# A change to a kernel

A Trainium2 kernel in Tile. Each change is traced through the code before it is run; then its result is given, and at the end why.

## The inputs

From the reference program:

~~~python
D_MODEL = 1024
BATCH = 1
SEQ = 1024
DEPTH = 1
DEC_BATCH = 1
DEC_SEQ = 1024
PAST_LEN = 128
N_MEM = 256
DA_HEADS = 4
DA_DH = D_MODEL // 16
DA_DV = 2 * DA_DH
DA_W = DA_HEADS * DA_DV
CV_W = D_MODEL // 4
CONV_K = 3
MX_HEADS = 4
MX_DH = D_MODEL // 16
MX_W = MX_HEADS * MX_DH
MIX_W = DA_W + CV_W + MX_W
QK_W = 2 * DA_HEADS * DA_DH
SPLITS = (QK_W, QK_W, DA_W, DA_W, CV_W, CV_W, CV_W, CV_W, MX_W, MX_W)
IN_W = sum(SPLITS)
ROPE_THETA = 500000.0
ROT_DIM = DA_DH // 4
Q_BLOCK = 128
ALPHA = (2 * DEPTH) ** 0.25
BETA = (8 * DEPTH) ** -0.25
LN_EPS = 1e-5
kernel_name = "hybrid_diffattn_shortconv_memxattn_encoder"
_first_inputs = setup_inputs
_narrow_inputs = setup_inputs
~~~

The reference program's inputs, by name, type and shape:

~~~text
x_prompt: float32 [1, 1024, 1024]
x_sample: float32 [1, 1024, 1024]
mem_prompt: float32 [1, 256, 1024]
mem_sample: float32 [1, 256, 1024]
in_ln_g: float32 [1024]
in_ln_b: float32 [1024]
w_in: float32 [1, 1024, 3584]
w_mem_kv: float32 [1, 1024, 512]
lam_q1: float32 [1, 64]
lam_k1: float32 [1, 64]
lam_q2: float32 [1, 64]
lam_k2: float32 [1, 64]
subln_g: float32 [1, 128]
conv_w: float32 [1, 3, 256]
w_o: float32 [1, 1024, 1024]
ln_g: float32 [1, 1024]
ln_b: float32 [1, 1024]
~~~

## The kernel

This version passes the check below. Parts that the changes do not touch are left out, as marked.

~~~python
import heapq
import math
from contextlib import ExitStack
import numpy as np
import concourse.bass as bass
import concourse.tile as tile
from concourse import mybir
from concourse.masks import make_identity
from concourse._compat import with_exitstack
F32 = mybir.dt.float32
F32R = mybir.dt.float32r
AF = mybir.ActivationFunctionType
ALU = mybir.AluOpType
AX = mybir.AxisListType
PSUM = bass.MemoryType.PSUM
DRAM = bass.MemoryType.DRAM
P = 128
D = 1024
S = 1024
HS = 512
KB = D // P
H = 4
DH = 64
NMEM = 256
ROT = 16
THETA = 500000.0
ALPHA = 2.0 ** 0.25
EPS = 1e-5
LAM_INIT = 0.8 - 0.6 * math.exp(0.0)
QSCALE = DH ** -0.5
Q0, K0, V0, G0 = 0, 512, 1024, 1536
CB, CC, CH, CG = 2048, 2304, 2560, 2816
QM, GM = 3072, 3328
MKV = 3584
LAG = 2200
FD = 800
MD = 800
SETS = (("A", 1), ("B", 1), ("N", 6), ("V", 4), ("G", 4), ("CB", 2), ("CC", 2), ("CH", 2), ("CG", 2),
        ("QM", 2), ("GM", 2), ("MK", 2), ("MV", 2))
TILE = {}
for _n, _c in SETS:
    for _j in range(_c):
        TILE[_n, _j] = len(TILE)
NT = len(TILE)
def column_order():
    hc = np.arange(8)[:, None] * DH
    tiles = []
    for off in (0, ROT // 2):
        x = (hc + off + np.arange(ROT // 2)[None, :]).reshape(-1)
        tiles.append(np.concatenate([Q0 + x, K0 + x]))
    rest = (hc + ROT + np.arange(DH - ROT)[None, :]).reshape(-1)
    tiles.extend(np.concatenate([Q0 + rest, K0 + rest]).reshape(6, P))
    for base, n in ((V0, 4), (G0, 4), (CB, 2), (CC, 2), (CH, 2), (CG, 2), (QM, 2), (GM, 2), (MKV, 4)):
        for j in range(n):
            tiles.append(base + j * P + np.arange(P))
    return np.concatenate(tiles)
def rope_tables():
    inv = (np.float32(THETA) ** (-np.arange(0, ROT, 2, dtype=np.float32) / np.float32(ROT))).astype(np.float32)
    ang = np.arange(S, dtype=np.float32)[:, None] * inv[None, :]
    out = np.zeros((2, P, 2, HS), np.float32)
    for i, f in enumerate((np.cos, np.sin)):
        t = f(ang).astype(np.float32).T
        full = np.tile(t, (16, 1))
        full[:64] *= np.float32(QSCALE)
        out[0, :, i] = full[:, :HS]
        out[1, :, i] = full[:, HS:]
    return out
class Flow:
    def __init__(self):
        self.t, self.n, self.due = 0.0, 0, []
    def pe(self, ns):
        self.t += ns
        while self.due and self.due[0][0] <= self.t:
            heapq.heappop(self.due)[2]()
    def after(self, ns, fn):
        done = []
        def once():
            if not done:
                done.append(True)
                fn()
        self.n += 1
        heapq.heappush(self.due, (self.t + ns, self.n, once))
        return once
    def flush(self):
        while self.due:
            self.t = max(self.t, self.due[0][0])
            heapq.heappop(self.due)[2]()
@with_exitstack
def encoder(ctx, tc, x0, x1, xt1, memt, wt, wo, cols, lam4, rope, ln_rows, y0, y1):
    nc = tc.nc
    X, Y = (x0, x1), (y0, y1)
    fl = Flow()
    after = fl.after
    ctx.enter_context(tc.manual_schedule())
    pool = ctx.enter_context(tc.tile_pool(name="sb", bufs=1))
    dram = ctx.enter_context(tc.tile_pool(name="dr", bufs=1, space=DRAM))
    psS = ctx.enter_context(tc.tile_pool(name="psS", bufs=2, space=PSUM))
    psF = ctx.enter_context(tc.tile_pool(name="psF", bufs=1, space=PSUM))
    psT = ctx.enter_context(tc.tile_pool(name="psT", bufs=1, space=PSUM))
    psO = ctx.enter_context(tc.tile_pool(name="psO", bufs=1, space=PSUM))
    BUFS = dict(wraw=2, wh=2, wl=2, raw=2, kst=3, qraw=2, qd=3, vh=2, vl=2, e0=8, e1=1, tr=2, th=2, tl=2,
                ev=4, gt=2, og=2, sq=1, rb=1, xt=2, r0=4, cu=1, cy=1, small=16)
    def sb(shape, dt, tag, name):
        return pool.tile(shape, dt, tag=tag, name=name, bufs=BUFS.get(tag, 1))
    dma = nc.sync.dma_start
    V, G, A, T = nc.vector, nc.gpsimd, nc.scalar, nc.tensor
    def hi_of(out, x, scale=1.0):
        G.tensor_scalar(out, x, scale, 1.0, op0=ALU.mult, op1=ALU.mult)
    def lo_of(out, x, hi, eng=None):
        (eng or V).tensor_tensor(out, x, hi.bitcast(F32), op=ALU.subtract)
    def flat(t, offset, ap):
        return bass.AP(tensor=t.tensor, offset=t.offset + offset, ap=ap)
    const = {}
    def constants():
        ident = const["ident"] = pool.tile([P, P], F32, name="ident")
        make_identity(nc, ident)
        ones = const["ones"] = pool.tile([P, 1], F32, name="ones")
        G.memset(ones, 1.0)
        mhalf = const["mhalf"] = pool.tile([P, 8], F32, name="mhalf")
        G.memset(mhalf, -0.5)
        ccol = const["ccol"] = pool.tile([P, 32], F32, name="ccol")
        dma(ccol, cols)
        lamt = const["lamt"] = sb([P, 4, DH], F32, "rb", "lamt")
        dma(lamt, flat(lam4, 0, [[0, P], [DH, 4], [1, DH]]))
    def small_constants():
        ccol, lamt = const["ccol"], const["lamt"]
        gain = const["gain"] = pool.tile([P, 1], F32, name="gain")
        V.tensor_scalar(gain, ccol[:, 22:23], 0.5 * (1.0 - LAM_INIT), None, op0=ALU.mult)
        cwh = const["cwh"] = pool.tile([P, 2, 3], F32, name="cwh")
        V.tensor_scalar(cwh, ccol[:, 16:22].rearrange("p (j k) -> p j k", j=2), 0.5, None, op0=ALU.mult)
        lpr = sb([P, 2, DH], F32, "sq", "lpr")
        V.tensor_tensor(lpr[:, 0], lamt[:, 0], lamt[:, 1], op=ALU.mult)
        V.tensor_tensor(lpr[:, 1], lamt[:, 2], lamt[:, 3], op=ALU.mult)
        ls = pool.tile([P, 2], F32, name="ls")
        V.reduce_sum(ls, lpr, axis=AX.X)
        le = pool.tile([P, 2], F32, name="le")
        A.activation(le, ls, AF.Exp)
        lam = pool.tile([P, 1], F32, name="lam")
        V.tensor_scalar(lam, le[:, 0:1], le[:, 1:2], LAM_INIT, op0=ALU.subtract, op1=ALU.add)
        lamneg = const["lamneg"] = pool.tile([P, 1], F32, name="lamneg")
        V.tensor_scalar(lamneg, lam, -1.0, None, op0=ALU.mult)
    def dt_(shape, name):
        return dram.tile(shape, F32, name=name)
    qk_d = [dt_([16, DH, S], f"qk{g}") for g in range(2)]
    g_d = [dt_([H, P, S], f"gate{g}") for g in range(2)]
    qm_d = [dt_([2, P, S], f"qm{g}") for g in range(2)]
    gm_d = [dt_([2, P, S], f"gm{g}") for g in range(2)]
    km_d = dt_([2, P, 2 * NMEM], "km")
    vm_d = dt_([4, P, NMEM], "vm")
    mix_d = [[dt_([KB, P, HS], f"mix{g}_{i}") for i in range(2)] for g in range(2)]
    st_d = dt_([2, S], "st")
    stats = [pool.tile([P, 8, 2], F32, name=f"st{g}") for g in range(2)]
    hT = {}
    def new_hT(half):
        for k in range(KB):
            for n in "hl":
                hT[n, k, half] = sb([P, HS], F32R, f"{n}{k}_{half}", f"hT{n}{k}_{half}")
    def row_stats(g, t, xt):
        st = stats[g]
        bs = sb([P, 2, 6], F32, "small", "bs")
        for j in range(2):
            V.bn_stats(bs[:, j, :], xt[:, j * HS:(j + 1) * HS])
        mv = sb([P, 2], F32, "small", "mv")
        V.bn_aggr(mv, bs)
        ve = sb([P, 1], F32, "small", "ve")
        V.tensor_scalar(ve, mv[:, 1:2], EPS, None, op0=ALU.add)
        V.tensor_scalar(st[:, t, 0:1], mv[:, 0:1], -1.0, None, op0=ALU.mult)
        G.tensor_tensor(st[:, t, 1:2], ve, const["mhalf"][:, 0:1], op=ALU.pow)
    xs = []
    def load_x(t):
        xs.append(sb([P, D], F32, ("kst", "kst", "kst", "qd", "qd", "qd", "cu", "cy")[t], "x"))
        dma(xs[t], X[0][t * P:(t + 1) * P, :])
    def norm_tile(t):
        st = stats[0]
        V.tensor_scalar(xs[t], xs[t], st[:, t, 0:1], st[:, t, 1:2], op0=ALU.add, op1=ALU.mult)
    def norm_transpose(half, kb):
        gcol, bcol = const["ccol"][:, 0:8], const["ccol"][:, 8:16]
        pt = psS.tile([P, S], F32, tag="s", name="pt")[:, 0:HS]
        for i in range(4):
            T.transpose(pt[:, i * P:(i + 1) * P], xs[4 * half + i][:, kb * P:(kb + 1) * P], const["ident"])
        hf = sb([P, HS], F32, "xt", "hf")
        A.activation(hf, pt, AF.Identity, bias=bcol[:, kb:kb + 1], scale=gcol[:, kb:kb + 1])
        hi_of(hT["h", kb, half], hf)
        lo_of(hT["l", kb, half], hf, hT["h", kb, half])
        fl.pe(440)
    def stats_step(t):
        x = sb([P, D], F32, "cu" if t % 2 else "cy", "xs")
        dma(x, X[1][t * P:(t + 1) * P, :])
        def run():
            row_stats(1, t, x)
            if t == 7:
                for i in range(2):
                    after(2000, lambda i=i: dma(flat(st_d, i * S, [[1, P], [P, 8]]), stats[1][:, :, i]))
        after(5000, run)
    def second_norm(half, gap):
        gcol, bcol = const["ccol"][:, 0:8], const["ccol"][:, 8:16]
        rows = sb([P, 2, HS], F32, "cu" if half else "cy", "strow")
        dma(rows, flat(st_d, half * HS, [[0, P], [S, 2], [1, HS]]))
        new_hT(half)
        c = slice(half * HS, half * HS + HS)
        def step(kb):
            x = sb([P, HS], F32, "xt", "xt")
            dma(x, xt1[kb * P:(kb + 1) * P, c])
            hi, lo = hT["h", kb, half], hT["l", kb, half]
            after(2300, lambda: V.tensor_tensor(x, x, rows[:, 0], op=ALU.add))
            after(3000, lambda: V.tensor_tensor(x, x, rows[:, 1], op=ALU.mult))
            after(4100, lambda: A.activation(x, x, AF.Identity, bias=bcol[:, kb:kb + 1], scale=gcol[:, kb:kb + 1]))
            after(4800, lambda: hi_of(hi, x))
            after(5400, lambda: lo_of(lo, x, hi))
        for kb in range(KB):
            after(kb * gap, lambda kb=kb: step(kb))
    raws, split = {}, {}
    def weights_load(key):
        if key not in raws:
            raw = sb([P, D], F32, "wraw", "wraw")
            dma(raw, wt[TILE[key]])
            raws[key] = raw
    def weights_split(key, eng=None):
        if key not in split:
            weights_load(key)
            raw = raws.pop(key)
            wh = sb([P, D], F32R, "wh", "wh")
            wl = sb([P, D], F32R, "wl", "wl")
            hi_of(wh, raw)
            if eng is V:
                after(1500, lambda: lo_of(wl, raw, wh, V))
            else:
                lo_of(wl, raw, wh, G)
            split[key] = wh, wl
    class Fillers:
        def __init__(self, items):
            self.items = items
            self.i = self.k = self.bank = 0
            self.tiles = [(it[0], it[1]) if it[0] not in ("do", "out") else None for it in items]
        def done(self):
            return self.i >= len(self.items)
        def ahead(self, i):
            out = []
            for key in self.tiles[i:]:
                if key is not None and (not out or out[-1] != key):
                    out.append(key)
                if len(out) == 3:
                    break
            return out
        def step(self):
            while not self.done() and self.items[self.i][0] == "do":
                self.items[self.i][1]()
                self.i += 1
            if self.done():
                return False
            name, j, g, half = self.items[self.i]
            if name == "out":
                outs[8 * g + j].passes(half, self.k)
                self.k += 1
                if self.k == KB:
                    self.i += 1
                    self.k = 0
                return True
            key = (name, j)
            if self.k == 0:
                keys = self.ahead(self.i)
                for old in [o for o in split if o not in keys[:2]]:
                    del split[old]
                weights_split(key)
                self.keys = keys
                self.ps = self.next_bank(f"p{name}")
            wh, wl = split[key]
            kb, ps = self.k, self.ps
            k = slice(kb * P, (kb + 1) * P)
            if name in ("MK", "MV"):
                hh, hl = memh[kb][:, 0], memh[kb][:, 1]
            else:
                hh, hl = hT["h", kb, half], hT["l", kb, half]
            T.matmul(ps, wh[:, k], hh, start=kb == 0, stop=False)
            T.matmul(ps, wh[:, k], hl, start=False, stop=False)
            T.matmul(ps, wl[:, k], hh, start=False, stop=kb == KB - 1)
            self.k += 1
            if self.k == 1:
                if len(self.keys) > 1:
                    weights_split(self.keys[1], None if self.tiles[self.i] == self.tiles[self.i - 1] or self.i < n_first else V)
                if len(self.keys) > 2:
                    weights_load(self.keys[2])
            if self.k == KB:
                self.i += 1
                self.k = 0
                EVAC[name](ps, j, g, half)
            fl.pe(650)
            return True
        def next_bank(self, name):
            self.bank ^= 1
            return psF.tile([P, HS], F32, tag=f"f{self.bank}", name=name)
        def side_bank(self, shape, name):
            return psF.tile(shape, F32, tag=f"f{self.bank ^ 1}", name=name)
        def left(self):
            return sum(KB for it in self.items[self.i:] if it[0] != "do") - self.k
    def store(dst, src, ns=1500):
        after(ns, lambda: dma(dst, src))
    rot = {}
    def evac_a(ps, j, g, half):
        cs = sb([P, 2, HS], F32, "raw", "cs")
        dma(cs, rope[half])
        t = [sb([P, HS], F32, "ev", f"rt{i}") for i in range(2)]
        V.tensor_tensor(t[0], ps, cs[:, 0], op=ALU.mult)
        V.tensor_tensor(t[1], ps, cs[:, 1], op=ALU.mult)
        rot["a"] = cs, t
    def evac_b(ps, j, g, half):
        cs, t = rot["a"]
        u = [sb([P, HS], F32, "ev", f"ru{i}") for i in range(2)]
        V.tensor_tensor(u[0], ps, cs[:, 1], op=ALU.mult)
        V.tensor_tensor(u[1], ps, cs[:, 0], op=ALU.mult)
        def join():
            G.tensor_tensor(t[0], t[0], u[0], op=ALU.subtract)
            G.tensor_tensor(t[1], u[1], t[1], op=ALU.add)
            for i in range(2):
                store(qk_d[g][:, 48 + 8 * i:56 + 8 * i, half * HS:half * HS + HS], t[i], 2500)
        after(1500, join)
    def evac_n(ps, j, g, half):
        s = sb([P, HS], F32, "ev", "qks")
        A.activation(s, ps, AF.Copy, scale=QSCALE if j < 3 else 1.0)
        r, i = 0, j // 3
        while r < P:
            n, o = divmod((j % 3) * P + r, 48)
            cnt = min(48 - o, P - r)
            store(qk_d[g][8 * i + n, o:o + cnt, half * HS:half * HS + HS], s[r:r + cnt, :])
            r += cnt
# ... lines 326 to 332 left out
        def turn():
            pt = fillers.side_bank([P, 4, P], "pvt")
            for i in range(4):
                T.transpose(pt[:, i, :], s[:, i * P:(i + 1) * P], const["ident"])
            vt = sb([P, 4, P], F32, "ev", "vt")
            A.activation(vt, pt, AF.Copy)
            after(1500, lambda: hi_of(vh, vt))
            after(3000, lambda: lo_of(vl, vt, vh))
            fl.pe(440)
        extra.append((fl.t + 3000, turn))
    def silu2(out, ps):
        th = sb([P, HS], F32, "ev", "tanh")
        A.activation(th, ps, AF.Tanh, scale=0.5)
        V.scalar_tensor_tensor(out, th, 1.0, ps, op0=ALU.add, op1=ALU.mult)
    def evac_gate(dst):
        def go(ps, j, g, half):
            s = sb([P, HS], F32, "ev", "gs")
            silu2(s, ps)
            store(dst[g][j, :, half * HS:half * HS + HS], s, 2500)
        return go
    def evac_qm(ps, j, g, half):
        s = sb([P, HS], F32, "ev", "qms")
        A.activation(s, ps, AF.Copy, scale=QSCALE)
        store(qm_d[g][j, :, half * HS:half * HS + HS], s)
    cv = {}
    def evac_cc(ps, j, g, half):
        s = sb([P, HS], F32, "ev", "ccs")
        A.activation(s, ps, AF.Copy)
        cv["c", half] = s
# ... lines 362 to 377 left out
    def evac_cb(ps, j, g, half):
        y = cv["y"][:, half * HS:half * HS + HS]
        V.tensor_tensor(y, ps, y, op=ALU.mult)
    def evac_cg(ps, j, g, half):
        s2 = sb([P, HS], F32, "ev", "s2")
        silu2(s2, ps)
        y = cv["y"]
        def join():
            G.tensor_tensor(s2, s2, y[:, half * HS:half * HS + HS], op=ALU.mult)
            store(mix_d[g][half][4 + j], s2, 2000)
        after(2000, join)
    memh = []
    def load_mem(kb):
        raw = sb([P, HS], F32, ("th", "tl", "og", "gt")[kb % 4], "mraw")
        dma(raw, memt[kb])
        memh.append([sb([P, 2, HS], F32R, "e0", "memh"), raw])
    def split_mem(kb):
        t, raw = memh[kb]
        A.activation(t[:, 0], raw, AF.Copy)
        lo_of(t[:, 1], raw, t[:, 0])
        memh[kb] = t
    def evac_mk(ps, j, g, half):
        s = sb([P, HS], F32, "ev", "mks")
        A.activation(s, ps, AF.Copy)
        store(km_d[j], s)
    def evac_mv(ps, j, g, half):
        s = sb([P, HS], F32, "ev", "mvs")
        A.activation(s, ps, AF.Copy)
        def turn():
            pt = fillers.side_bank([P, 4, P], "pmt")
            for i in range(4):
                T.transpose(pt[:, i, :], s[:, i * P:(i + 1) * P], const["ident"])
            o = sb([P, 4, P], F32, "ev", "mvo")
            A.activation(o, pt, AF.Copy)
            fl.pe(440)
            store(vm_d.rearrange("t p c -> p t c")[:, :, j * P:(j + 1) * P], o)
        extra.append((fl.t + 2000, turn))
    EVAC = dict(A=evac_a, B=evac_b, N=evac_n, V=evac_v, G=evac_gate(g_d), CB=evac_cb, CC=evac_cc, CH=evac_ch,
                CG=evac_cg, QM=evac_qm, GM=evac_gate(gm_d), MK=evac_mk, MV=evac_mv)
    extra = []
    def run_extra(force=False):
        while extra and (force or 3 <= fillers.k):
            due = min(extra, key=lambda x: x[0])
            if not force and due[0] > fl.t:
                return
            extra.remove(due)
            due[1]()
    class Job:
        def __init__(self, g, h, half):
            self.g, self.h, self.half = g, h, half
            self.mem = h is None
            self.t = {}
            self.tiles, self.qd, self.k, self.late, self.fresh = [], {}, None, [], []
# ... lines 431 to 433 left out
                self.kraw = sb([P, 4, NMEM], F32, "raw", "kmraw")
# ... lines 435 to 437 left out
                self.vraw = sb([P, 2, NMEM], F32, "raw", "vmraw")
# ... lines 439 to 442 left out
                    raw = sb([P, S], F32, "raw", "kraw")
# ... lines 444 to 467 left out
        def load_q(self, i):
            if self.mem:
                raw = sb([P, 4, P], F32, "qraw", "qmraw")
                for r in range(2):
                    dma(raw[r * DH:(r + 1) * DH],
                        flat(qm_d[self.g], self.half * HS + i * P, [[S, DH], [DH * S, 4], [1, P]]))
            else:
                raw = sb([P, HS], F32, "qraw", "qraw")
                dma(raw, flat(qk_d[self.g], (2 * self.h + i) * DH * S + self.half * HS, [[0, 2], [S, DH], [1, HS]]))
            self.qd[i] = raw
        def split_q(self, i):
            raw = self.qd[i]
            qd = sb([P, 2] + list(raw.shape[1:]), F32R, "qd", "qd")
            hi_of(qd[:, 0], raw)
            self.fresh.append(after(LAG, lambda: lo_of(qd[:, 1], raw, qd[:, 0], V if self.mem else G)))
            self.qd[i] = qd
        def load_gates(self):
            self.gt = []
            for p in range(2 if self.mem else 1):
                gt = sb([P, HS], F32, "gt", "gt")
                src = gm_d[self.g][p] if self.mem else g_d[self.g][self.h]
                dma(gt, src[:, self.half * HS:self.half * HS + HS])
                self.gt.append(gt)
        def score(self, qt, c):
            ps = psS.tile([P, S], F32, tag="s", name="ps")
            while self.fresh:
                self.fresh.pop(0)()
            if self.mem:
# ... lines 496 to 501 left out
                e = sb([P, S], F32, "e0", "em")
# ... lines 503 to 507 left out
                def norm(h):
                    if h == 0:
                        V.reciprocal(r, sm)
                    s = slice(h * NMEM, (h + 1) * NMEM)
                    G.tensor_scalar(e[:, s], e[:, s], r[:, h:h + 1], 1.0, op0=ALU.mult, op1=ALU.mult)
# ... lines 513 to 515 left out
                fl.pe(900)
                return
            if c == 0 and qt == 0:
                self.r0 = sb([P, 4], F32, "r0", "r0")
# ... lines 520 to 529 left out
            ec = sb([P, S], F32, f"e{c}", f"e{c}")
            A.activation(ec, ps, AF.Exp, bias=mx[:, c:c + 1], accum_out=sm[:, c:c + 1])
            self.e.append(ec)
            if c == 1:
                e = self.e
                r = sb([P, 2], F32, "small", "r")
                def combine():
                    st = sb([P, 1], F32, "small", "ssum")
                    V.reciprocal(r, sm)
                    V.tensor_scalar(st, sm[:, 0:1], r[:, 1:2], const["lamneg"], op0=ALU.mult, op1=ALU.mult)
                    V.tensor_copy(self.r0[:, qt:qt + 1], r[:, 0:1])
                    V.scalar_tensor_tensor(e[0], e[1], st, e[0], op0=ALU.mult, op1=ALU.add)
                self.late.append(after(2500, combine))
                self.tiles.append(e[0])
            fl.pe(860)
        def turn(self, u):
            while self.late:
                self.late.pop(0)()
            pt = psT.tile([P, HS], F32, tag="t", name="pt")
            for i in range(4):
                T.transpose(pt[:, i * P:(i + 1) * P], self.tiles[i][:, u * P:(u + 1) * P], const["ident"])
            tr = sb([P, HS], F32, "tr", "tr")
            A.activation(tr, pt, AF.Copy)
            th = sb([P, HS], F32R, "th", "th")
            tl = sb([P, HS], F32R, "tl", "tl")
            self.t[u] = th, tl
            def halves():
                hi_of(th, tr)
                self.t[u] = th, tl, after(900, lambda: lo_of(tl, tr, th))
            self.t[u] = th, tl, after(1400, halves)
            fl.pe(440)
        def av(self, u):
            while len(self.t[u]) > 2:
                th, tl, fn = self.t[u]
                self.t[u] = th, tl
                fn()
            th, tl = self.t.pop(u)
            if self.mem:
                h, kb = u // 2, u % 2
                if kb == 0:
                    self.po = psO.tile([P, HS], F32, tag="o", name="po")
                v = self.k[1][:, kb * 4 + h].rearrange("p s d -> p (s d)")
                T.matmul(self.po, v, th, start=kb == 0, stop=False)
                T.matmul(self.po, v, tl, start=False, stop=kb == 1)
                if kb == 1:
                    self.end_mem(h)
                fl.pe(432)
            else:
                if u == 0:
                    self.po = psO.tile([P, HS], F32, tag="o", name="po")
                vh, vl = vhl[self.g, self.h]
                T.matmul(self.po, vh[:, u, :], th, start=u == 0, stop=False)
                T.matmul(self.po, vl[:, u, :], th, start=False, stop=False)
                T.matmul(self.po, vh[:, u, :], tl, start=False, stop=u == 7)
                fl.pe(648)
                if u == 7:
                    self.end_head()
        def end_mem(self, h):
            po, p, r0 = self.po, h // 2, (h % 2) * DH
            bot = sb([DH, HS], F32, "sq", "bot")
            A.activation(bot, po[DH:P, :], AF.Copy)
            if h % 2 == 0:
                self.og = sb([P, HS], F32, "og", "ogm")
            og = self.og
            V.tensor_tensor(og[r0:r0 + DH, :], po[0:DH, :], bot, op=ALU.add)
            if h % 2 == 1:
                gt = self.gt[p]
                V.scalar_tensor_tensor(og, og, 0.5, gt, op0=ALU.mult, op1=ALU.mult)
                store(mix_d[self.g][self.half][6 + p], og)
        def end_head(self):
            po = self.po
            self.sq = sb([P, HS], F32, "sq", "sq")
            A.activation(self.sq, po, AF.Square)
            self.og = sb([P, HS], F32, "og", "og")
            V.scalar_tensor_tensor(self.og, po, const["gain"], self.gt[0], op0=ALU.mult, op1=ALU.mult)
            extra.append((fl.t + 5000, self.rms))
        def rms(self):
# ... lines 607 to 614 left out
            G.tensor_tensor(ms, ms, const["mhalf"][:, 0:4], op=ALU.pow)
            G.tensor_tensor(rs, ms, r0, op=ALU.mult)
            g, h, half, og = self.g, self.h, self.half, self.og
            rd = dram.tile([4, P], F32, name=f"rd{g}_{h}_{half}")
            rb = sb([P, HS], F32, "rb", "rb")
            def back():
                dma(rd.rearrange("i p -> p i"), rs)
                dma(rb, flat(rd, 0, [[0, P], [1, HS]]))
            after(1500, back)
            def fin():
                G.tensor_tensor(og, og, rb, op=ALU.mult)
                store(mix_d[g][half][h], og)
            after(8000, fin)
            fl.pe(100)
    def job_steps(job, before, nxt):
        prev, prev2 = before
        out = []
        def add(*fns):
            out.append([f for f in fns if f])
        def pf(fn, *a):
            return lambda: fn(*a)
        def av(j, u):
            return pf(j.av, u) if j else None
        def tu(u):
            return pf(prev.turn, u) if prev else None
        new_head = nxt and not (nxt.g == job.g and nxt.h == job.h)
        for s in range(4):
            if job.mem:
                sc = [[pf(job.score, s, 0)], []]
                if s < 3:
                    sc[0].append(pf(job.split_q, s + 1))
                    if s < 2:
                        sc[0].append(pf(job.load_q, s + 2))
            else:
                sc = [[pf(job.score, s, c)] for c in range(2)]
            if s == 1:
                if prev:
                    sc[0].append(prev.load_gates)
                if nxt and new_head:
                    sc[0].append(nxt.load_keys)
            if s == 2 and nxt:
                sc[1].append(pf(nxt.load_q, 0))
                sc[1].append(pf(nxt.load_q, 1))
                if new_head:
                    sc[1].append(pf(nxt.split_keys, 0))
            if s == 3 and nxt:
                sc[0].append(pf(nxt.split_q, 0))
                if new_head:
                    sc[1].append(pf(nxt.split_keys, 1))
                else:
                    sc[1].append(lambda: setattr(nxt, "k", job.k))
                if not nxt.mem:
                    sc[1].append(pf(nxt.split_q, 1))
            for i in range(2):
                u = 2 * s + i
                add(*sc[i])
                add(av(prev2, 6 + i) if s == 0 else av(prev, u - 2), tu(u))
        return [x for x in out if x]
    def run(steps, until):
        total = fillers.left() - sum(KB for it in fillers.items[until:] if it[0] != "do")
        done = 0
        for n, step in enumerate(steps):
            for fn in step:
                fn()
            while done < total * (n + 1) // len(steps):
                fillers.step()
                done += 1
                run_extra()
    W = {}
    def load_wo(n, gap):
        def step(kb):
            raw = sb([P, HS], F32, "ev" if n else "xt", "woraw")
            dma(raw, wo[kb * P:(kb + 1) * P, n * HS:(n + 1) * HS])
            wh = sb([P, HS], F32R, f"h{kb}_{n}", f"woh{kb}_{n}")
            wl = sb([P, HS], F32R, f"l{kb}_{n}", f"wol{kb}_{n}")
            W[kb, n] = wh, wl
            def split():
                hi_of(wh, raw)
                after(1200, lambda: lo_of(wl, raw, wh))
            after(2500, split)
        for kb in range(KB):
            after(kb * gap, lambda kb=kb: step(kb))
    W["rows"] = []
    def load_rows():
        i = len(W["rows"])
        for tag in ("wh", "wl"):
            r = sb([P, D], F32, tag, f"lnrow{i}")
            dma(r, flat(ln_rows, len(W["rows"]) * D, [[0, P], [1, D]]))
            W["rows"].append(r)
    class Out:
        def __init__(self, g, t):
            self.g, self.t = g, t
        def load(self):
            g, t = self.g, self.t
            self.mr = sb([P, KB, P], F32, "wraw", "mraw")
            dma(self.mr, mix_d[g][t // 4].rearrange("k p c -> p k c")[:, :, (t % 4) * P:(t % 4 + 1) * P])
            self.xt = sb([P, D], F32, ("raw", "raw", "cu", "cy", "e1", "kst", "e0", "e0")[t] if g == 0 else "e0", "xr")
            dma(self.xt, X[g][t * P:(t + 1) * P, :])
        def prepare(self):
            tags = ("e1", "kst") if (self.g, self.t) == (0, 1) else ("vh", "vl")
            self.mh = sb([P, KB, P], F32R, tags[0], "mixh")
            A.activation(self.mh, self.mr, AF.Copy)
            self.ml = sb([P, KB, P], F32R, tags[1], "mixl")
            self.late = after(1500, lambda: lo_of(self.ml, self.mr, self.mh))
        def residual(self):
            xt, st = self.xt, stats[self.g]
            ag, ab = W["rows"][0:2]
            A.activation(xt, xt, AF.Identity, bias=W["shift", self.g][:, self.t:self.t + 1], scale=st[:, self.t, 1:2])
            after(1000, lambda: V.tensor_tensor(xt, xt, ag, op=ALU.mult))
            for n in range(2):
                c = slice(n * HS, n * HS + HS)
                after(2200 + 2000 * n, lambda c=c: G.tensor_tensor(xt[:, c], xt[:, c], ab[:, c], op=ALU.add))
# ... lines 727 to 742 left out
        def finish(self):
# ... lines 744 to 747 left out
            G.tensor_scalar(ve, mv[:, 1:2], 1.0, EPS, op0=ALU.mult, op1=ALU.add)
            G.tensor_tensor(ve, ve, const["mhalf"][:, 0:1], op=ALU.pow)
            y = self.xt
            def centre(c):
                V.scalar_tensor_tensor(y[:, c], y[:, c], mv[:, 0:1], lg[:, c], op0=ALU.subtract, op1=ALU.mult)
            def scale(c):
                V.scalar_tensor_tensor(y[:, c], y[:, c], ve, lb[:, c], op0=ALU.mult, op1=ALU.add)
                dst = Y[self.g][self.t * P:(self.t + 1) * P, c]
                if self.g == 0 and self.t < 4:
                    store(dst, y[:, c], 3000)
                else:
                    A.dma_start(dst, y[:, c])
            for n in range(2):
                c = slice(n * HS, n * HS + HS)
                after(FD * n, lambda c=c: centre(c))
                after(FD * (2 + n), lambda c=c: scale(c))
    def items(g, names, halves):
        return [(n.rstrip("0123456789"), int(n.lstrip("ABCGHKMNQV") or 0), g, half)
                for n in names.split() for half in halves]
    first = "A B N0 N3 V0"
    last = "QM0 QM1 GM0 GM1 G3"
    both = (0, 1)
    plan = [
        [(0, "N1 N4", both)], [(0, "N2 N5 V1", both)], [(0, "G1 CC0 CH0", both)], [(0, "CB0 CG0 V2", both)],
        [(0, "G2 CC1 CH1", both)], [(0, "CB1 CG1 V3", both)], [(0, last, (0,))], [(0, last, (1,))],
        [(1, first, (0,)), (1, first, (1,))], [(1, "G0 N1", both)],
        [(1, "N4 N2", both)], [(1, "N5 V1", both)], [(1, "G1 CC0 CH0", both)], [(1, "CB0 V2", both)],
        [(1, "CG0 G2", both)], [(1, "CC1 CH1 V3", both)], [(1, "QM0 QM1 G3", both)],
        [(1, "GM0 GM1 CB1 CG1", (0,))], [(1, "GM0 GM1 CB1 CG1", (1,))],
    ]
    its = [("MK", 0, 0, 0), ("MK", 1, 0, 0), ("MV", 0, 0, 0), ("MV", 1, 0, 0)]
    its += items(0, first, (0,)) + items(0, first + " G0", (1,)) + items(0, "G0", (0,))
    n_first = len(its)
    until = []
    for group in plan:
        for g, names, halves in group:
            its += items(g, names, halves)
        until.append(len(its))
    outs = [Out(g, t) for g in range(2) for t in range(8)]
    def start_out():
        outs[0].load()
        outs[1].load()
        after(4000, outs[0].prepare)
    def rows_out():
        load_rows()
        for g in range(2):
            W["shift", g] = sb([P, 8], F32, f"shift{g}", "shift")
            G.tensor_tensor(W["shift", g], stats[g][:, :, 0], stats[g][:, :, 1], op=ALU.mult)
        after(3000, lambda: [G.tensor_scalar(r, r, ALPHA, 1.0, op0=ALU.mult, op1=ALU.mult) for r in W["rows"][:2]])
        after(4000, outs[0].residual)
    def ahead(t, what, ns=0):
        def go():
            for w in what.split():
                after(ns, getattr(outs[t], w)) if ns else getattr(outs[t], w)()
        return ("do", go)
    n_last = len(its) - 1
    its[n_last:] = [("do", rows_out), its[n_last], ("do", load_rows), ("do", outs[1].prepare), ("do", lambda: load_wo(1, 1200))]
    its[n_last - 1:n_last - 1] = [("do", lambda: after(1500, start_out))]
    its += [("out", 0, 0, 0), ahead(1, "residual"), ahead(2, "load"), ("out", 1, 0, 0)]
    until[-1] = len(its)
    its += [("out", 0, 0, 1), ahead(2, "prepare residual", 3500), ahead(3, "load"), ("out", 1, 0, 1)]
    for t in range(2, 16):
        its += [("out", t % 8, t // 8, 0)]
        if t < 15:
            its += [ahead(t + 1, "prepare residual")]
        if t < 14:
            its += [ahead(t + 2, "load")]
        its += [("out", t % 8, t // 8, 1)]
        if t == 3:
            until.append(len(its))
    fillers = Fillers(its)
    early = []
    jobs = [Job(g, h, half) for g in range(2) for h in (0, 1, 2, 3, None) for half in range(2)]
    weights_load(("MK", 0))
    for kb in range(KB):
        load_mem(kb)
    weights_load(("MK", 1))
    constants()
    for t in range(4):
        load_x(t)
    weights_split(("MK", 0))
    for kb in range(KB):
        split_mem(kb)
    weights_split(("MK", 1))
    new_hT(0)
    new_hT(1)
    small_constants()
    for t in range(8):
        if t > 3:
            after(2500 + 1500 * (t - 4), lambda t=t: load_x(t))
        at = 2500 + 1600 * t if t < 4 else 20500 + 1800 * (t - 4)
        after(at, lambda t=t: row_stats(0, t, xs[t]))
        after(at + 1700, lambda t=t: norm_tile(t))
    for kb in range(KB):
        early.append((11000 + 900 * kb, lambda kb=kb: norm_transpose(0, kb)))
    for kb in range(KB):
        early.append((31000 + 1700 * kb, lambda kb=kb: norm_transpose(1, kb)))
    while fillers.i < n_first:
        fillers.step()
        run_extra()
        while early and early[0][0] <= fl.t:
            early.pop(0)[1]()
        if fillers.k == 4 and fillers.i == n_first - 3:
            jobs[0].load_keys()
            jobs[0].load_q(0)
            jobs[0].load_q(1)
        if fillers.k == 6 and fillers.i == n_first - 2:
            for c in range(2):
                jobs[0].split_keys(c)
                jobs[0].split_q(c)
    before = [None, None]
    for n, job in enumerate(jobs):
        if n < 2:
            for i in range(4):
                after(1000 + 8000 * i, lambda t=4 * n + i: stats_step(t))
        if n in (7, 8):
            second_norm(n - 7, 3300)
        if n == 18:
            load_wo(0, 2500)
        run(job_steps(job, before, jobs[n + 1] if n + 1 < len(jobs) else None), until[n])
        before = [job, before[0]]
    last_job = jobs[-1]
    last_job.load_gates()
    for u in range(10):
        if u < 2:
            before[1].av(6 + u)
        else:
            last_job.av(u - 2)
        if u < 8:
            last_job.turn(u)
        for k in range(4):
            fillers.step()
    while not fillers.done():
        fillers.step()
    fl.flush()
def kernel(x_prompt, x_sample, mem_prompt, mem_sample, in_ln_g, in_ln_b, w_in, w_mem_kv,
# ... lines 884 to 886 left out
    def a(v):
        return np.asarray(v)
    w = np.concatenate([a(w_in)[0], a(w_mem_kv)[0]], axis=1)
    wt = w[:, column_order()].reshape(KB, P, NT, P).transpose(2, 1, 0, 3).reshape(NT, P, KB * P)
    memt = np.concatenate([a(mem_prompt)[0].T, a(mem_sample)[0].T], axis=1).reshape(KB, P, 2 * NMEM)
    cols = np.zeros((P, 32), np.float32)
    cols[:, 0:8] = a(in_ln_g).reshape(KB, P).T
    cols[:, 8:16] = a(in_ln_b).reshape(KB, P).T
    cols[:, 16:22] = a(conv_w)[0].reshape(3, 2, P).transpose(2, 1, 0).reshape(P, 6)
    cols[:, 22] = a(subln_g)[0]
    lam4 = np.concatenate([a(lam_q1), a(lam_k1), a(lam_q2), a(lam_k2)], axis=0)
    ln_rows = np.stack([a(in_ln_g), a(in_ln_b), a(ln_g).reshape(-1), a(ln_b).reshape(-1)])
    arrays = {
        "x0": a(x_prompt)[0], "x1": a(x_sample)[0], "xt1": a(x_sample)[0].T, "memt": memt, "wt": wt,
        "wo": a(w_o)[0], "cols": cols, "lam4": lam4, "rope": rope_tables(), "ln_rows": ln_rows,
    }
    arrays = {f"in_{n}": np.ascontiguousarray(v) for n, v in arrays.items()}
    nc = bacc.Bacc("TRN2", target_bir_lowering=False, num_devices=1, dynamic_dma_scratch_size=1024)
    args = [nc.dram_tensor(n, v.shape, mybir.dt.from_np(v.dtype), kind="ExternalInput").ap() for n, v in arrays.items()]
    args += [nc.dram_tensor(f"out_{i}", (S, D), F32, kind="ExternalOutput").ap() for i in range(2)]
    with tile.TileContext(nc) as tc:
        encoder(tc, *args)
    r = run_bass_kernel_spmd(nc, [arrays], core_ids=[0])
    return tuple(r.results[0][f"out_{i}"].reshape(1, S, D) for i in range(2))
~~~

## The check

Each version is built for the chip and then run in the instruction-level simulator with its race detector on. The run must end, and the outputs must be finite and agree with the reference within bounds. A version can fail by a data race, a semaphore race, a deadlock, NaN or inf, wrong values, a read of memory that it has not written, or a refusal by the build. The simulator fills memory that was never written with NaN and refuses most reads of bytes that still belong to an earlier tile. Tile gives a tile its slot at its first write; tiles of one tag take their slots in the order in which the code first writes them, while other ready work may be reordered; a deadlock over slots is found when the kernel is built.

## Change 1, to the kernel above

~~~diff
--- before.py
+++ after.py
@@ -32,6 +32,12 @@
 CB, CC, CH, CG = 2048, 2304, 2560, 2816
 QM, GM = 3072, 3328
 MKV = 3584
+X1, X2, X3 = 3000, 4200, 6200
+PD = 1000
+T0, T1 = 2500, 18000
+N0, G1 = 14500, 2000
+XL, Y1 = 24000, 3500
+WARM = 18
 LAG = 2200
 FD = 800
 MD = 800
@@ -86,9 +92,9 @@
             self.t = max(self.t, self.due[0][0])
             heapq.heappop(self.due)[2]()
 @with_exitstack
-def encoder(ctx, tc, x0, x1, xt1, memt, wt, wo, cols, lam4, rope, ln_rows, y0, y1):
+def encoder(ctx, tc, x0, x1, xt0, xt1, memt, wt, wo, cols, lam4, rope, ln_rows, y0, y1):
     nc = tc.nc
-    X, Y = (x0, x1), (y0, y1)
+    X, XT, Y = (x0, x1), (xt0, xt1), (y0, y1)
     fl = Flow()
     after = fl.after
     ctx.enter_context(tc.manual_schedule())
@@ -148,9 +154,9 @@
     km_d = dt_([2, P, 2 * NMEM], "km")
     vm_d = dt_([4, P, NMEM], "vm")
     mix_d = [[dt_([KB, P, HS], f"mix{g}_{i}") for i in range(2)] for g in range(2)]
-    st_d = dt_([2, S], "st")
+    st_d = [dt_([2, S], f"stat{g}") for g in range(2)]
     stats = [pool.tile([P, 8, 2], F32, name=f"st{g}") for g in range(2)]
-    hT = {}
+    hT, W = {}, {("shift", g): pool.tile([P, 8], F32, name=f"shift{g}") for g in range(2)}
     def new_hT(half):
         for k in range(KB):
             for n in "hl":
@@ -165,7 +171,7 @@
         ve = sb([P, 1], F32, "small", "ve")
         V.tensor_scalar(ve, mv[:, 1:2], EPS, None, op0=ALU.add)
         V.tensor_scalar(st[:, t, 0:1], mv[:, 0:1], -1.0, None, op0=ALU.mult)
-        G.tensor_tensor(st[:, t, 1:2], ve, const["mhalf"][:, 0:1], op=ALU.pow)
+        after(PD, lambda: G.tensor_tensor(st[:, t, 1:2], ve, const["mhalf"][:, 0:1], op=ALU.pow))
     xs = []
     def load_x(t):
         xs.append(sb([P, D], F32, ("kst", "kst", "kst", "qd", "qd", "qd", "cu", "cy")[t], "x"))
@@ -183,49 +189,71 @@
         hi_of(hT["h", kb, half], hf)
         lo_of(hT["l", kb, half], hf, hT["h", kb, half])
         fl.pe(440)
+    def keep_stats(g, t0, t1):
+        n, st, shift = t1 - t0, stats[g], W["shift", g]
+        G.tensor_tensor(shift, st[:, :, 0], st[:, :, 1], op=ALU.mult)
+        def keep():
+            for i, v in enumerate((shift[:, t0:t1], st[:, t0:t1, 1])):
+                dma(flat(st_d[g], i * S + t0 * P, [[1, P], [P, n]]), v)
+        after(1000, keep)
     def stats_step(t):
         x = sb([P, D], F32, "cu" if t % 2 else "cy", "xs")
         dma(x, X[1][t * P:(t + 1) * P, :])
         def run():
             row_stats(1, t, x)
             if t == 7:
-                for i in range(2):
-                    after(2000, lambda i=i: dma(flat(st_d, i * S, [[1, P], [P, 8]]), stats[1][:, :, i]))
+                after(2000, lambda: keep_stats(1, 0, 8))
         after(5000, run)
-    def second_norm(half, gap):
+    def norm_rows(g, half, gap, tag, times, xs=None):
         gcol, bcol = const["ccol"][:, 0:8], const["ccol"][:, 8:16]
-        rows = sb([P, 2, HS], F32, "cu" if half else "cy", "strow")
-        dma(rows, flat(st_d, half * HS, [[0, P], [S, 2], [1, HS]]))
-        new_hT(half)
+        rows = sb([P, 2, HS], F32, tag, "strow")
+        dma(rows, flat(st_d[g], half * HS, [[0, P], [S, 2], [1, HS]]))
         c = slice(half * HS, half * HS + HS)
         def step(kb):
-            x = sb([P, HS], F32, "xt", "xt")
-            dma(x, xt1[kb * P:(kb + 1) * P, c])
+            if xs:
+                x = xs[kb // 2][:, kb % 2]
+            else:
+                x = sb([P, HS], F32, "xt", "xt")
+                dma(x, XT[g][kb * P:(kb + 1) * P, c])
             hi, lo = hT["h", kb, half], hT["l", kb, half]
-            after(2300, lambda: V.tensor_tensor(x, x, rows[:, 0], op=ALU.add))
-            after(3000, lambda: V.tensor_tensor(x, x, rows[:, 1], op=ALU.mult))
-            after(4100, lambda: A.activation(x, x, AF.Identity, bias=bcol[:, kb:kb + 1], scale=gcol[:, kb:kb + 1]))
-            after(4800, lambda: hi_of(hi, x))
-            after(5400, lambda: lo_of(lo, x, hi))
+            gk, bk, shift = gcol[:, kb:kb + 1], bcol[:, kb:kb + 1], lo.bitcast(F32)
+            after(times[0], lambda: A.activation(shift, rows[:, 0], AF.Identity, bias=bk, scale=gk))
+            after(times[0], lambda: V.scalar_tensor_tensor(x, x, gk, rows[:, 1], op0=ALU.mult, op1=ALU.mult))
+            def close():
+                G.tensor_tensor(x, x, shift, op=ALU.add)
+                hi_of(hi, x)
+            after(times[1], close)
+            after(times[2], lambda: lo_of(lo, x, hi))
         for kb in range(KB):
             after(kb * gap, lambda kb=kb: step(kb))
     raws, split = {}, {}
-    def weights_load(key):
+    def weights_load(key, c=slice(0, D)):
         if key not in raws:
-            raw = sb([P, D], F32, "wraw", "wraw")
-            dma(raw, wt[TILE[key]])
-            raws[key] = raw
-    def weights_split(key, eng=None):
+            raws[key] = sb([P, D], F32, "wraw", "wraw")
+        elif c.start == 0:
+            return
+        dma(raws[key][:, c], wt[TILE[key]][:, c])
+    def weights_split(key, eng=None, parts=1):
         if key not in split:
             weights_load(key)
             raw = raws.pop(key)
             wh = sb([P, D], F32R, "wh", "wh")
             wl = sb([P, D], F32R, "wl", "wl")
-            hi_of(wh, raw)
+            if parts > 1:
+                for i in range(parts):
+                    c = slice(i * D // parts, (i + 1) * D // parts)
+                    hi_of(wh[:, c], raw[:, c])
+                    lo_of(wl[:, c], raw[:, c], wh[:, c], G)
+                split[key] = wh, wl
+                return
+            if fillers.i < n_first:
+                A.activation(wh, raw, AF.Copy)
+            else:
+                hi_of(wh, raw)
             if eng is V:
                 after(1500, lambda: lo_of(wl, raw, wh, V))
             else:
-                lo_of(wl, raw, wh, G)
+                after(1500, lambda: lo_of(wl, raw, wh, V)) if 1 < fillers.i < n_first else lo_of(wl, raw, wh, G)
             split[key] = wh, wl
     class Fillers:
         def __init__(self, items):
@@ -538,7 +566,7 @@
                     V.reciprocal(r, sm)
                     V.tensor_scalar(st, sm[:, 0:1], r[:, 1:2], const["lamneg"], op0=ALU.mult, op1=ALU.mult)
                     V.tensor_copy(self.r0[:, qt:qt + 1], r[:, 0:1])
-                    V.scalar_tensor_tensor(e[0], e[1], st, e[0], op0=ALU.mult, op1=ALU.add)
+                    G.scalar_tensor_tensor(e[0], e[1], st, e[0], op0=ALU.mult, op1=ALU.add)
                 self.late.append(after(2500, combine))
                 self.tiles.append(e[0])
             fl.pe(860)
@@ -554,7 +582,7 @@
             tl = sb([P, HS], F32R, "tl", "tl")
             self.t[u] = th, tl
             def halves():
-                hi_of(th, tr)
+                A.activation(th, tr, AF.Copy)
                 self.t[u] = th, tl, after(900, lambda: lo_of(tl, tr, th))
             self.t[u] = th, tl, after(1400, halves)
             fl.pe(440)
@@ -680,7 +708,6 @@
                 fillers.step()
                 done += 1
                 run_extra()
-    W = {}
     def load_wo(n, gap):
         def step(kb):
             raw = sb([P, HS], F32, "ev" if n else "xt", "woraw")
@@ -790,9 +817,6 @@
         after(4000, outs[0].prepare)
     def rows_out():
         load_rows()
-        for g in range(2):
-            W["shift", g] = sb([P, 8], F32, f"shift{g}", "shift")
-            G.tensor_tensor(W["shift", g], stats[g][:, :, 0], stats[g][:, :, 1], op=ALU.mult)
         after(3000, lambda: [G.tensor_scalar(r, r, ALPHA, 1.0, op0=ALU.mult, op1=ALU.mult) for r in W["rows"][:2]])
         after(4000, outs[0].residual)
     def ahead(t, what, ns=0):
@@ -818,30 +842,47 @@
     fillers = Fillers(its)
     early = []
     jobs = [Job(g, h, half) for g in range(2) for h in (0, 1, 2, 3, None) for half in range(2)]
-    weights_load(("MK", 0))
-    for kb in range(KB):
+    a, b = slice(0, HS), slice(HS, D)
+    weights_load(("MK", 0), a)
+    load_mem(0)
+    weights_load(("MK", 0), b)
+    for kb in range(1, KB):
         load_mem(kb)
-    weights_load(("MK", 1))
+    weights_load(("MK", 1), a)
+    weights_load(("MK", 1), b)
     constants()
-    for t in range(4):
-        load_x(t)
-    weights_split(("MK", 0))
+    load_x(0)
+    load_x(1)
+    warm = psT.tile([P, HS], F32, tag="t", name="warm")
+    for i in range(WARM):
+        T.transpose(warm[:, 0:P], const["ident"], const["ident"])
+    weights_split(("MK", 0), parts=2)
+    weights_load(("MV", 0))
+    load_x(2)
+    load_x(3)
     for kb in range(KB):
         split_mem(kb)
-    weights_split(("MK", 1))
+    weights_split(("MK", 1), parts=2)
     new_hT(0)
     new_hT(1)
     small_constants()
     for t in range(8):
         if t > 3:
             after(2500 + 1500 * (t - 4), lambda t=t: load_x(t))
-        at = 2500 + 1600 * t if t < 4 else 20500 + 1800 * (t - 4)
+        at = T0 + 1600 * t if t < 4 else T1 + 1600 * (t - 4)
         after(at, lambda t=t: row_stats(0, t, xs[t]))
-        after(at + 1700, lambda t=t: norm_tile(t))
+        if t < 4:
+            after(at + 1700, lambda t=t: norm_tile(t))
+    after(T1 + 4 * 1600 + 1000, lambda: keep_stats(0, 4, 8))
+    xq = []
+    def load_xt():
+        for k in range(4):
+            xq.append(sb([P, 2, HS], F32, "e0", "xq"))
+            dma(xq[k], xt0[2 * k * P:2 * (k + 1) * P, HS:S].rearrange("(k p) c -> p k c", p=P))
+    after(XL, load_xt)
+    after(T1 + 4 * 1600 + 4000, lambda: norm_rows(0, 1, G1, "e1", (Y1, Y1 + 1000, Y1 + 2500), xq))
     for kb in range(KB):
-        early.append((11000 + 900 * kb, lambda kb=kb: norm_transpose(0, kb)))
-    for kb in range(KB):
-        early.append((31000 + 1700 * kb, lambda kb=kb: norm_transpose(1, kb)))
+        early.append((N0 + 900 * kb, lambda kb=kb: norm_transpose(0, kb)))
     while fillers.i < n_first:
         fillers.step()
         run_extra()
@@ -861,7 +902,8 @@
             for i in range(4):
                 after(1000 + 8000 * i, lambda t=4 * n + i: stats_step(t))
         if n in (7, 8):
-            second_norm(n - 7, 3300)
+            new_hT(n - 7)
+            norm_rows(1, n - 7, 3300, "cu" if n == 8 else "cy", (X1, X2, X3))
         if n == 18:
             load_wo(0, 2500)
         run(job_steps(job, before, jobs[n + 1] if n + 1 < len(jobs) else None), until[n])
@@ -897,7 +939,7 @@
     lam4 = np.concatenate([a(lam_q1), a(lam_k1), a(lam_q2), a(lam_k2)], axis=0)
     ln_rows = np.stack([a(in_ln_g), a(in_ln_b), a(ln_g).reshape(-1), a(ln_b).reshape(-1)])
     arrays = {
-        "x0": a(x_prompt)[0], "x1": a(x_sample)[0], "xt1": a(x_sample)[0].T, "memt": memt, "wt": wt,
+        "x0": a(x_prompt)[0], "x1": a(x_sample)[0], "xt0": a(x_prompt)[0].T, "xt1": a(x_sample)[0].T, "memt": memt, "wt": wt,
         "wo": a(w_o)[0], "cols": cols, "lam4": lam4, "rope": rope_tables(), "ln_rows": ln_rows,
     }
     arrays = {f"in_{n}": np.ascontiguousarray(v) for n, v in arrays.items()}
~~~

### Trace

1. The diff, hunk by hunk.
 - Constants: delays and `WARM`.
 - Signature: `xt0` and `XT`.
 - `st_d` becomes two DRAM tiles. `W` moves up and holds two `shift` tiles from the start.
 - `row_stats`: the `pow` is deferred by `PD`.
 - `keep_stats` is new: it fills `shift` and stores shift and rstd rows. `norm_rows` replaces `second_norm` (tags `e1`, `cy`, `cu`, `xt`, with `lo` as scratch).
 - `weights_load` takes a column slice. `weights_split` gains parts, an Activation high half and a deferred V low half.
 - `combine` ends on G; `halves` uses A.
 - `rows_out` loses its shift computation.
 - Start-up: split loads, 18 warm transposes in psT tag `t`, early MV0 load, `load_xt` into tag `e0`, and no second `norm_transpose`.
 - Jobs 7 and 8 call `norm_rows`. The input arrays gain `xt0`.

2. Names and argument order. `args` follows the dict: x0, x1, xt0, xt1, memt, which is the new signature. `W["rows"] = []` still runs later on the same dict. The shift tiles have the shape of the removed ones, so SBUF growth is nil.

3. Can `norm_tile` read rstd before the deferred `pow`? `row_stats(0,t)` is due at `at` and runs at most one PE step later, under 650 ns in this phase. The `pow` is due before at+1650; `norm_tile` is due at at+1700. The heap pops it first, so the code order is write, then read. In `stats_step`, t = 7 queues the `pow` at +1000 and `keep_stats` at +2000 from the same moment. The `ve` tile comes from 16 `small` slots, and far fewer than 16 are taken in that gap.

4. Does `keep_stats(0,4,8)` see all eight columns? Row statistics 7 is due at 22800 and `keep_stats` at 25400. It writes the whole `shift` tile, which `residual` later needs for t = 0..7, and stores columns 4..7 at offsets 512..1023. `norm_rows(0,1,...)` reads exactly 512..1023 of both rows, due at 28400; `keep` is due about 26410. For g = 1 all eight columns are stored. The unwritten first half of `st_d[0]` is never read.

5. Do the xq tiles overtake memh? Tag `e0` has 8 slots, all held by memh until MV1 has read them. Running the clock:
 - Step 23 ends at 14950 and the first `norm_transpose` moves it to 15390. Step 24 ends at 16040, then two transposes give 16920.
 - MV1 kb0: 17570, transpose 18010. kb1: 18660, two transposes 19540. kb2: 20190, MV0's turn 20630, two transposes 21510.
 - kb3 22160, kb4 22810, kb5 23460, kb6 24110.
 
 `load_xt`, due at 24000, fires after the kb6 matmuls are emitted, so memh 0..6 have all their readers in the code and four slots can be freed without any later instruction. `xq` is full before `norm_rows` at 28450.

6. Is hT of half 1 ready for the first half-1 A item? Steps start from 28450 every 2000; the last runs by about 43100 and its low half by about 49750. The first half-1 matmul follows 72 filler steps, eight transposes and two turns: 46800 + 3520 + 880 = 51200. Writers precede readers in code. Rows in `e1` and xq in `e0` also finish long before job 0's scores.

7. Arithmetic of `norm_rows`. A gives `shift = gk*(-mean*rstd) + bk`; V gives `x*gk*rstd`; G adds; then high and low. That is the normalised value. `lo` is scratch: A writes it, G reads it in `close`, and V overwrites it at `times[2]`, in code order, with Tile tracking the read before the overwrite. The last writer before any matmul outputs to the F32R `lo`. Whether the builder objects to the earlier F32 write through the bitcast is not settled by any line here.

8. Slots of `xt` for group 1: two slots, gap 3300, low half now at 6200 after a step that may itself be late. In job 8, step 0 runs at 900, so its low half is due at 7100, while step 2 is due at 6600 and emits its DMA first. Sync then waits on a V instruction emitted later. Would V wait, before that, on a DMA behind it? The dangerous caller is `evac_a`, whose `dma(cs, rope[half])` is read by V at once. It belongs to filler step 8: after five steps the clock is 4150, then av and turn give 5238, then 5888 and 6538. `evac_a` is emitted at 6538 before `fl.pe` moves to 7188, where step 2 and the low half pop together. The rope DMA therefore stands ahead of the blocked one on sync. The next window, 13200 to 13388, meets no `evac_a`; the half-1 one is at filler step 48, after the normalisation has ended. No cycle.

9. Weights. A second `weights_load` with start 512 fills the other half; a repeated default call returns. MV0 takes MK0's `wraw` slot after MK0's splits are emitted. For the deferred V low half, the next key is split at k = 1, leaving eight steps of 650 before its first matmul, above 1500. The initial MK0 and MK1 are split without delay. At i = 1 the low half goes to G at once. `wraw` holds only two live tiles.

10. Warm transposes write 128 fp32 columns of one bank from `ident`, which `constants()` makes first. They stay on the PE, and the tile has no reader; the next `t` tile is a job's `pt`. The banks remain 4 + 2 + 1 + 1 = 8.

11. Engine moves. `G.scalar_tensor_tensor` has only SBUF operands, and the Trainium skill bars GpSimd just from PSUM; it does not list this instruction for that engine. `e1` has one slot: `combine` comes 2500 after its score, while the next c = 1 score comes about 6900 later in job 0 and later still with a previous job, so no write waits on a G instruction behind it. `A.activation(th, tr, AF.Copy)` writes F32R as `split_mem` does, and `lo_of` subtracts that same high half.

12. Left out, among others: evac_v, evac_ch, score in part, rms and finish; nothing rests on them. No fault was met. The riskiest new access is the xq load into memh's slots, closed by the kb6 matmuls preceding the 24110 pop. What remains open is a builder rule on the bitcast scratch or the GpSimd instruction. The forecast is that the version passes.

Verdict before the run: it passes the check (chance of passing: 82 in 100).

### Result

The version was refused by the build.

~~~text
ValueError: I-1116: Engine Pool is invalid for TensorScalarPtr instruction. Must be DVE. A scalar_tensor_tensor runs only on the Vector engine (DVE), and the compiler refuses the program. Use nc.vector.scalar_tensor_tensor
  line 315, in step: fl.pe(650)
  line 80, in pe: heapq.heappop(self.due)[2]()
  line 86, in once: fn()
  line 569, in combine: G.scalar_tensor_tensor(e[0], e[1], st, e[0], op0=ALU.mult, op1=ALU.add)
~~~

## Trying a fix

The message refuses `G.scalar_tensor_tensor(e[0], e[1], st, e[0], ...)` at line 569: Pool is invalid for that instruction, which must be on DVE. The change set this off by replacing `V` with `G` in `combine`. The first score at `c == 1` queues `combine` 2500 later, and line 315's `fl.pe(650)` pops it, so the build stops on first reaching it. All operands are in SBUF, so no PSUM rule is at issue: step 11 asked only where the operands lie. A repair must multiply `e[1]` by `st` and add `e[0]` with instructions that the engine has. `V` does this in one instruction, as before; two `G` instructions would also do, but add an intermediate write. The other printed `scalar_tensor_tensor` calls, including the new one in `norm_rows`, already use `V`.

~~~diff
--- before.py
+++ after.py
@@ -567,5 +567,5 @@
                     V.tensor_scalar(st, sm[:, 0:1], r[:, 1:2], const["lamneg"], op0=ALU.mult, op1=ALU.mult)
                     V.tensor_copy(self.r0[:, qt:qt + 1], r[:, 0:1])
-                    G.scalar_tensor_tensor(e[0], e[1], st, e[0], op0=ALU.mult, op1=ALU.add)
+                    V.scalar_tensor_tensor(e[0], e[1], st, e[0], op0=ALU.mult, op1=ALU.add)
                 self.late.append(after(2500, combine))
                 self.tiles.append(e[0])
~~~

The patched line is the one that the passing kernel had, so the refusal goes and no tile or slot is added. `combine` waits on values whose writers are emitted before it, so `V` has no new wait on later work. The build had already reached job 0's scores, past the start-up code. What may still show is a slot cycle in group 1's `norm_rows`, or an objection to the F32 scratch in the F32R `lo` tile. Chance of passing: 83 in 100.

The patched version was refused by the build.

~~~text
DOES NOT COMPILE: [INTERNAL_ERROR] [NCC_INLA001] Unhandled exception with message: === BIR verification failed ===
Reason: Instruction output is consumed by FP32r matmult I-779 but is not rounded to FP32r
Instruction: I-607
Opcode: Activation
Instruction Source: (Activation: I-607)Source Kernel "kernel:"File "kernel.py",line 220
Output index: 0
Argument AP:
Access Pattern: [[512,128],[1,512]]
Offset: 0
Memory Location: {hTl0_1_211}@SB<0,137216>(128x2048)#Internal DebugInfo: <hTl0_1_211||[128, 512]>
[cut]
~~~

### A second try, on top of the first

The first fault is gone: the Pool refusal no longer appears, and another one that it hid now shows. I-607 is the `Activation` in `step` of `norm_rows`; it writes the scratch `shift = lo.bitcast(F32)` into `hTl0_1_211`. I-779, an FP32r matmul, consumes that memory. Although `lo_of` overwrites the scratch before any matmul, the verifier rejects the unrounded write. The message is cut after the memory location. This settles the doubt of trace step 7. A repair must keep every F32 intermediate out of `lo`; rounding the shift to F32R would lose bits. Since `gk*x*rstd + (gk*shift + bk)` equals `gk*(x*rstd + shift) + bk`, all three passes can work in place in `x`, on V, G and A, with no scratch and no new slot.

~~~diff
--- before.py
+++ after.py
@@ -217,9 +217,9 @@
                 dma(x, XT[g][kb * P:(kb + 1) * P, c])
             hi, lo = hT["h", kb, half], hT["l", kb, half]
-            gk, bk, shift = gcol[:, kb:kb + 1], bcol[:, kb:kb + 1], lo.bitcast(F32)
-            after(times[0], lambda: A.activation(shift, rows[:, 0], AF.Identity, bias=bk, scale=gk))
-            after(times[0], lambda: V.scalar_tensor_tensor(x, x, gk, rows[:, 1], op0=ALU.mult, op1=ALU.mult))
+            gk, bk = gcol[:, kb:kb + 1], bcol[:, kb:kb + 1]
+            after(times[0], lambda: V.tensor_tensor(x, x, rows[:, 1], op=ALU.mult))
             def close():
-                G.tensor_tensor(x, x, shift, op=ALU.add)
+                G.tensor_tensor(x, x, rows[:, 0], op=ALU.add)
+                A.activation(x, x, AF.Identity, bias=bk, scale=gk)
                 hi_of(hi, x)
             after(times[1], close)
~~~

`lo` is now written only by `lo_of`, in F32R, and `hi` only by `hi_of`, so the rounding refusal should go. The three times and both `xt` slots stay as they were. The added wait is inside `close`: G's high half waits on A, which waits on G's add, all emitted in that order, so no cycle arises there. What remains is a slot cycle on `xt` between sync and the late low half, or a fault in a left-out part. Chance of passing: 82 in 100.

The patched version passed the check.

The pass confirms that both refusals are gone, with no slot cycle or wrong value in the check; the patched version was not run on a chip. The patch cures both faults. It gives up the move of `combine`'s last line to G, and A's separate shift beside V's pass. No other printed place needs mending. Try 1's "asked only where the operands lie" is false: step 11 also raised a doubt about this instruction on that engine.

## Why change 1 failed

Two rules decide. By the first message, `scalar_tensor_tensor` exists only on the Vector engine, wherever its operands lie; before the change `combine` issued it on `V`.

By the second, an `Activation` whose output location feeds an FP32r matmul has to round to FP32r, and the build applied that to an earlier write which `lo_of` overwrites. Before the change `second_norm` worked in place in the F32 tile `x`, and `lo` received only the output of `lo_of`.

On a chip. The build refuses this version, so no program exists and nothing reaches a chip.

The trace in hindsight. Step 11 reached the line but did not settle it. Its point that the Trainium skill bars GpSimd just from PSUM tests memory access, not whether the engine has the instruction. The same step raised a doubt about the instruction on that engine; step 12 named it as open, yet its "No fault was met" and its forecast of a pass are false.

The printed kernel gave a hint. Every `scalar_tensor_tensor` printed there, in `combine`, `silu2`, `end_mem`, `end_head`, `centre` and `scale`, is on `V`. The printed `G` arithmetic is `tensor_scalar` and `tensor_tensor`, so the change made the first printed use of this operation there. The hint is not proof; the rule itself is the message's.

Steps 7 and 12 also left open the `lo.bitcast(F32)` scratch. The first message said nothing against it because the build had stopped earlier; the second run refused it. That the last write to `lo` is F32R, as step 7 said, did not satisfy the verifier. The slot argument of step 8 was not reached in the failing version; the patched version, with the same three times, met no slot deadlock.

To carry over. When a change moves an operation to another engine, check that the engine has that very instruction, apart from whether it can reach the operands. Keep F32 scratch out of a tile that feeds an FP32r matmul, even where a rounded write follows.
